# A change to a kernel

A Trainium2 kernel in raw Bass. Each change is traced through the code before it is run; then its result is given, and at the end why.

## The inputs

From the reference program:

~~~python
D_MODEL = 2048
BATCH = 1
SEQ = 256
DEPTH = 2
FFN_HIDDEN = ((8 * D_MODEL + 3 * 256 - 1) // (3 * 256)) * 256
SC_WIDTH = D_MODEL // 2
SC_KERNEL = 3
DN_HEADS = 8
DN_HEAD_DIM = 128
DN_WIDTH = DN_HEADS * DN_HEAD_DIM
DN_CONV = 4
DN_CHUNK = 64
HY_WIDTHS = [SC_WIDTH, SC_WIDTH, SC_WIDTH, 3 * DN_WIDTH, DN_WIDTH, DN_HEADS, DN_HEADS]
HY_COLS = sum(HY_WIDTHS)
NSA_HEADS = 16
NSA_KV_HEADS = 4
NSA_HEAD_DIM = 128
NSA_KV_WIDTH = NSA_KV_HEADS * NSA_HEAD_DIM
CMP_BLOCK = 32
CMP_STRIDE = 16
CMP_HIDDEN = 2 * NSA_HEAD_DIM
SEL_BLOCK = 64
N_SELECT = 16
WINDOW = 512
SEL_Q_BLOCK = 16
WIN_Q_BLOCK = 128
NSA_WIDTHS = [NSA_HEADS * NSA_HEAD_DIM] + [NSA_KV_WIDTH] * 6 + [3 * NSA_HEADS]
NSA_COLS = sum(NSA_WIDTHS)
ATTN_SCALE = NSA_HEAD_DIM ** -0.5
ROPE_THETA = 10000.0
LN_EPS = 1e-5
NORM_EPS = 1e-6
NEG_INF = -1e30
DEEPNORM_ALPHA = (2 * DEPTH) ** 0.25
DEEPNORM_BETA = (8 * DEPTH) ** -0.25
N_EVEN = (DEPTH + 1) // 2
N_ODD = DEPTH // 2
~~~

The reference program's inputs, by name, type and shape:

~~~text
x: float32 [1, 256, 2048]
positions: int32 [1, 256]
ln_mix_g: float32 [2, 2048]
ln_mix_b: float32 [2, 2048]
ln_ffn_g: float32 [2, 2048]
ln_ffn_b: float32 [2, 2048]
ffn_w_in: float32 [2, 2048, 11264]
ffn_w_out: float32 [2, 5632, 2048]
hy_w_in: float32 [1, 2048, 7184]
sc_conv_w: float32 [1, 3, 1024]
dn_conv_w: float32 [1, 4, 3072]
dn_a_log: float32 [1, 8]
dn_dt_bias: float32 [1, 8]
dn_norm_w: float32 [1, 128]
hy_w_out: float32 [1, 2048, 2048]
nsa_w_in: float32 [1, 2048, 5168]
cmp_pos_k: float32 [1, 32, 128]
cmp_w1_k: float32 [1, 4096, 256]
cmp_w2_k: float32 [1, 256, 128]
cmp_pos_v: float32 [1, 32, 128]
cmp_w1_v: float32 [1, 4096, 256]
cmp_w2_v: float32 [1, 256, 128]
nsa_w_out: float32 [1, 2048, 2048]
~~~

## The kernel

This version passes the check below. Parts that the changes do not touch are left out, as marked.

~~~python
from contextlib import ExitStack
import numpy as np
import concourse.bass as bass
from concourse import mybir
F32 = mybir.dt.float32
F32R = mybir.dt.float32r
I32 = mybir.dt.int32
ALU = mybir.AluOpType
ACT = mybir.ActivationFunctionType
AX = mybir.AxisListType
ds = bass.ds
P = 128
D = 2048
KT = D // P
# ... lines 15 to 17 left out
FFN = ((8 * D + 3 * 256 - 1) // (3 * 256)) * 256
FT = FFN // P
# ... lines 20 to 39 left out
RAW_SLOTS, HL_SLOTS = 4, 4
# ... lines 41 to 43 left out
def at(c, i=None, per=0):
    return c if i is None else i * per + c
class Plan:
    def __init__(self):
        self.slab, self.chunk = {}, {}
        s = c = 0
        for name, slabs, chunks in (
            ("qkv", 24, 6), ("ba", 1, 1), ("sc", 24, 6), ("z0", 4, 1), ("z1", 4, 1), ("out0", 16, 0),
            ("ffn0", 88, 22), ("fout0", FT, 0),
            ("vs", 4, 1), ("kc", 4, 1), ("gates", 1, 1), ("vc", 4, 1), ("w1", 8, 2), ("kv", 12, 3), ("q", 16, 4), ("out1", 16, 0),
            ("ffn1", 88, 22), ("fout1", FT, 0),
# ... lines 55 to 57 left out
def trunk(nc, x_in, positions, ln_mix_g, ln_mix_b, ln_ffn_g, ln_ffn_b, ffn_w_in, ffn_w_out,
# ... lines 59 to 62 left out
    S, C = plan.slab, plan.chunk
    ctx = ExitStack()
    with ctx:
# ... lines 66 to 68 left out
        def sb(name, shape, dt=F32, offset=None):
            size = 4 * int(np.prod(shape[1:]))
            if offset is None:
                offset = place[0]
                place[0] += (size + 31) // 32 * 32
            return nc.alloc_sbuf_tensor_at(name, shape, dt, offset=offset)
        raw = sb("raw", [P, RAW_SLOTS, 2048])
        w_hi = sb("w_hi", [P, HL_SLOTS, 1024], F32R)
        w_lo = sb("w_lo", [P, HL_SLOTS, 1024], F32R)
        xt_hi = sb("xt_hi", [P, KT, SEQ], F32R)
        xt_lo = sb("xt_lo", [P, KT, SEQ], F32R)
        x_at = place[0]
        x = sb("x", [P, NT, D])
        a_at = place[0]
        a_hi = sb("a_hi", [P, 4, SEQ], F32R)
        a_lo = sb("a_lo", [P, 4, SEQ], F32R)
        big_at = place[0]
        big = sb("big", [P, 12288])
        yt = sb("yt", [P, KT, SEQ])
        gb_at = place[0]
        gb = sb("gb", [P, 2, D])
        ident = sb("ident", [P, P])
        ones = sb("ones", [P, P])
        upper = sb("upper", [P, P])
        neg_lower = sb("neg_lower", [P, P])
        blk_mask = sb("blk_mask", [P, len(BLOCKS), P])
        on_blocks = sb("on_blocks", [P, 4, 2 * BASE])
        low_half = sb("low_half", [P, 6])
        lnT = sb("lnT", [P, 2, KT])
        stats = sb("stats", [P, NT, 4, 6])
        mv = sb("mv", [P, NT, 2])
        rstd = sb("rstd", [P, NT])
        nmr = sb("nmr", [P, NT])
        eps_ln = sb("eps_ln", [P, 1])
        eps_nm = sb("eps_nm", [P, 1])
        half_pi = sb("half_pi", [P, 1])
        sm = sb("sm", [P, 16, 16])
        misc_w = sb("misc_w", [P, 136])
# ... lines 107 to 122 left out
        dn_more = sb("dn_more", [P, 3, 2048], offset=x_at)
        row_more = sb("row_more", [P, SEQ + P], offset=a_at)
# ... lines 125 to 142 left out
        ba_out = yt[:, KT - 1, :]
        norm_sq, norm_q = (gb_flat[:, n:n + 512].rearrange("p (h d) -> p h d", h=4) for n in (3072, 3584))
        hT = big[:, 0:FT * SEQ].rearrange("p (f t) -> p f t", f=FT)
        yt_flat = yt[:, :, :].rearrange("p a t -> p (a t)")
        sg = yt_flat[:, 0:1024].rearrange("p (t n) -> p t n", t=NT)
        hid = yt_flat[:, 1024:2048].rearrange("p (t n) -> p t n", t=NT)
        used = 0
        qT = part(NH * SEQ, "p (h t) -> p h t", h=NH)
        ksT = part(2 * NG * SEQ, "p (b h t) -> p b h t", b=2, h=NG)
        gates_out = ksT[:, 0, 0, :]
        vs = part(2 * NT * 512, "p (b t n) -> p b t n", b=2, t=NT)
        kcT = part(2 * NG * SEQ, "p (b h t) -> p b h t", b=2, h=NG)
        kcmpT = part(64)
        vcmp = part(NG * DH, "p (g d) -> p g d", g=NG)
        w2 = part(2 * 2 * DH, "p (b k n) -> p b k n", b=2, k=2)
        neg_cmp = part(NT * NCMP, "p (t n) -> p t n", t=NT)
        ok_cmp = part(NT * NCMP, "p (t n) -> p t n", t=NT)
        cmp_h = yt_flat[:, 3840:3840 + CMPH]
        cmp_hT = part(128, "p (k n) -> p k n", k=2)
        neg_upper = part(2 * P, "p (a n) -> p a n", a=2)
        posT = part(2 * CMPB, "p (b l) -> p b l", b=2)
        rope_in = yt_flat[:, 0:1024].rearrange("p (t n) -> p t n", t=NT)
        rope_a = yt_flat[:, 1024:2048].rearrange("p (t n) -> p t n", t=NT)
        rope_b = yt_flat[:, 2048:3072].rearrange("p (t n) -> p t n", t=NT)
        cosb = yt_flat[:, 3072:3328].rearrange("p (t n) -> p t n", t=NT)
        sinb = yt_flat[:, 3328:3584].rearrange("p (t n) -> p t n", t=NT)
        cosc = yt_flat[:, 3584:3712]
        sinc = yt_flat[:, 3712:3840]
        blk_sum = yt_flat[:, 0:CMPB * NCG].rearrange("p (l r) -> p l r", l=CMPB)
        angle = yt_flat[:, 2048:2240].rearrange("p (a n) -> p a n", a=3)
        turns = yt_flat[:, 2240:2432].rearrange("p (a n) -> p a n", a=3)
        sc_more = sb("sc_more", [P, 2048], offset=a_at)
        sc_buf = [[base[:, 1024 * n:1024 * n + 1024] for n in range(2)] for base in (gb_flat, sc_more)]
        pT_buf = [gb_flat[:, 2048 + 1024 * n:3072 + 1024 * n].rearrange("p (k m) -> p k m", k=2) for n in range(2)]
        kc_flat = kcT.rearrange("p b h t -> p (b h t)")
        o_buf = kc_flat[:, 0:512].rearrange("p (h d) -> p h d", h=HPG)
        sc_cmp = [kc_flat[:, 512 + 64 * t:512 + 64 * t + HPG * NCMP].rearrange("p (h n) -> p h n", h=HPG) for t in range(NT)]
        pT_cmp = kc_flat[:, 640:1152]
        gates = sm[:, 8:14, :].rearrange("p a b -> p (a b)").rearrange("p (t n) -> p t n", t=NT)
        blk_n, blk_w = CMPB * NCG, CMPB * NCG + P - NCG
# ... lines 183 to 191 stand in the diff
        slab_in = [sem(f"slab_in{n}") for n in range(RAW_SLOTS)]
        first_in = [sem(f"first_in{n}") for n in range(RAW_SLOTS)]
        w_hi_ready, w_lo_ready = sem("w_hi_ready"), sem("w_lo_ready")
        half_used = sem("half_used")
        a_hi_ready, a_lo_ready = sem("a_hi_ready"), sem("a_lo_ready")
        pair_free = [sem(f"pair_free{n}") for n in range(2)]
        sp_ready = [sem(f"sp_ready{n}") for n in range(4)]
        sp_free = [sem(f"sp_free{n}") for n in range(4)]
        x_in_sem, xt_in, small_in, nsa_in, w2_in = sem("x_in_sem"), [sem(f"xt_in{q}") for q in range(8)], sem("small_in"), sem("nsa_in"), sem("w2_in")
        gb_in, out_done = sem("gb_in"), sem("out_done")
        consts, pool_chain, x_scaled = sem("consts"), sem("pool_chain"), sem("x_scaled")
        dve, act_done = sem("dve"), sem("act_done")
        var_ready, std_ready, nmr_ready, x_normed = sem("var_ready"), sem("std_ready"), sem("nmr_ready"), sem("x_normed")
        xt_hi_ready, xt_lo_ready = sem("xt_hi_ready"), sem("xt_lo_ready")
        stage_free, silu_done = sem("stage_free"), sem("silu_done")
        hT_ready = sem("hT_ready")
        bank_whole, xT_ready, yt_by_act, yt_by_dve = sem("bank_whole"), sem("xT_ready"), sem("yt_by_act"), sem("yt_by_dve")
        ident_ready, out_ready = sem("ident_ready"), sem("out_ready")
        out_by_pool = sem("out_by_pool")
        base_in_ready = sem("base_in_ready")
        gc_row_ready, gc_out, gc_in, beta_out, beta_in = sem("gc_row_ready"), sem("gc_out"), sem("gc_in"), sem("beta_out"), sem("beta_in")
        for_act, for_pe, from_act, gb_free = sem("for_act"), sem("for_pe"), sem("from_act"), sem("gb_free")
        block = ctx.enter_context(nc.Block())
        def pair(c):
            return bank[2 * (c % 2)], bank[2 * (c % 2) + 1]
        K, n_uses = {}, 0
        def uses(names):
            nonlocal n_uses
            for name in names:
                K[name] = n_uses
                n_uses += 1
        uses([("ba",)])
        uses([("norm", u) for u in range(8)])
        uses([("gc",)])
        uses([("ktok", hh) for hh in range(2)] + [("vtok", t, hh) for t in range(NT) for hh in range(2)])
# ... lines 227 to 237 left out
        uses([("o", 0, hh) for hh in range(2)] + [("v", 1, hh) for hh in range(2)] + [("o", 1, hh) for hh in range(2)])
        uses([("y", t, hh) for t in range(NT) for hh in range(2)])
        uses([("gates",), ("kh",), ("kcmp",), ("kcmpT",), ("vh",), ("vcmp",)])
        uses([("kv", b, a) for b in range(2) for a in range(2)])
        def scores_use(g, t):
            uses([("c", g, t)] + [("s", g, t, b, k) for b in range(2) for k in range(t + 1)])
        def probs_use(g, t):
            uses([("cT", g, t)] + [("pT", g, t, b, k) for b in range(2) for k in range(t + 1)])
        def outputs_use(g, t):
            uses([("co", g, t)] + [("po", g, t, b) for b in range(2)])
        uses([("q", a) for a in range(2)])
        scores_use(0, 0)
        for g in range(NG):
            scores_use(g, 1)
            if g:
                uses([("oT", g - 1, 1)])
            probs_use(g, 0)
            outputs_use(g, 0)
            uses([("oT", g, 0)])
            probs_use(g, 1)
            if g < NG - 1:
                uses([("q", 2 * g + 2 + a) for a in range(2)])
                scores_use(g + 1, 0)
            outputs_use(g, 1)
        uses([("oT", NG - 1, 1)])
        def softmax_row(t, n):
            return sm[:, (4 + n if t == 0 else 1 + n), :]
        def sp_bank(name):
            return bank[4 + K[name] % 4]
        def wait_sp(eng, name, i=None, per=0):
            eng.wait_ge(sp_ready[K[name] % 4], at(K[name] // 4 + 1, i, per // 4))
        HEAD = ("ffn0", "vs", "ffn1", "fout1")
        OUTER = (("out0", KT), ("fout0", FT), ("out1", KT), ("fout1", FT))
        TAIL = 3
        EARLY = {"out0": KT // 2, "out1": KT - HPG}
        def acc_bank(n, t, c):
# ... lines 274 to 293 stand in the diff
            return slice(4 * q, 4 * q + 4), slice(t * P, (t + 1) * P)
        def turn_no(n, t, q):
            return 8 * n + 4 * t + q + 1
        def wait_sp_read(eng, name):
            eng.wait_ge(sp_free[K[name] % 4], K[name] // 4 + 1)
        chunk_end = {}
        for name, m in (("ba", 0), ("z0", 1), ("z1", 1), ("qkv", 6), ("sc", 6), ("ffn0", 22), ("vs", 1), ("gates", 0), ("kc", 1), ("vc", 1), ("w1", 2),
                        ("kv", 3), ("q", 4), ("ffn1", 22)):
            for n in range(m or 1):
                chunk_end[C[name] + n] = 2 * S[name] + (8 * (n + 1) if m else 2)
        FP, n_fp = {}, 0
        def hands(names):
            nonlocal n_fp
            for name in names:
                n_fp += 1
                FP[name] = n_fp
        hands([("g",)])
        hands([("base", t, hh) for t, hh in units])
        for n in range(1, len(BLOCKS)):
            hands([("m", t, n, hh) for t, hh in units])
        for name in ("rhs", "on"):
            hands([(name, t, hh) for t in range(NT) for hh in range(2)])
        hands([("blocks", b) for b in range(2)] + [("keys",)] + [("rope", b) for b in ("ks", "kw", 0)] + [("probs", 0, 0)])
        for g in range(NG):
            hands([("heads", g, 0), ("probs", g, 1)] + [("rope", g + 1)] * (g < NG - 1) + [("heads", g, 1)]
                  + [("probs", g + 1, 0)] * (g < NG - 1))
        FA, n_fa = {("rope", 0): 26}, 26
        def told(names):
            nonlocal n_fa
            for name in names:
                n_fa += 1
                FA[name] = n_fa
        told([("scores", 0, 0, b) for b in range(3)])
        for g in range(NG):
            told([("scores", g, 1, b) for b in range(3)])
# ... lines 329 to 333 left out
        def _(sp):
            def slab(s, src, view, i=None, per=0):
                if s >= RAW_SLOTS:
                    sp.wait_ge(w_lo_ready, at(2 * (s - RAW_SLOTS) + 2, i, 2 * per))
# ... lines 338 to 340 left out
            def cols(w, quad, col):
                return w[quad * 512:(quad + 1) * 512, col].rearrange("(k p) n -> p k n", p=P)
            def small(name, w):
                lo = w.shape[-1] - P
                slab(S[name], w[:, lo:lo + P].rearrange("(k p) n -> p k n", p=P),
                     lambda v: v.rearrange("p (k n) -> p k n", k=KT))
            def chunk(s, w, col, i=None, per=0):
                for quad in range(4):
                    slab(s + quad, cols(w, quad, col), as_in, i, per)
# ... lines 350 to 353 left out
            def ffn(name, layer):
# ... lines 355 to 360 left out
                outer("fout" + name[-1], ffn_w_out[layer], FT)
            w = hy_w_in[0]
            for p in range(8):
                quad, hf = divmod(p, 2)
                v = slice(2 * p, 2 * p + 2)
                sp.dma_start(yt[:, v, :], x_by_feature[:, v, :]).then_inc(xt_in[p], 16)
                sp.dma_start(as_in(raw[:, quad, :])[:, 2 * hf:2 * hf + 2, :], cols(w, quad, slice(3 * SC, 3 * SC + CH))[:, 2 * hf:2 * hf + 2, :])\
                  .then_inc((slab_in if hf else first_in)[quad], 16)
# ... lines 369 to 373 left out
            for j in range(2):
                for n, lo in enumerate((SC, 2 * SC, 0)):
# ... lines 376 to 378 left out
            def early_outer(name, w):
# ... lines 380 to 384 left out
                for k in range(EARLY[name], KT):
# ... lines 386 to 388 left out
            if stop != "l0":
                w = nsa_w_in[0]
                chunk(S["vs"], w, slice(3072 + CH, 3072 + 2 * CH))
                for b, name in enumerate(("kc", "vc")):
# ... lines 393 to 395 left out
                for b, w1 in enumerate((cmp_w1_k, cmp_w1_v)):
# ... lines 397 to 399 left out
                for n, col in enumerate((0, 2, 3)):
# ... lines 401 to 403 left out
                early_outer("out1", nsa_w_out[0])
# ... lines 405 to 412 left out
        def _(pool):
# ... lines 414 to 430 left out
            for n, b in enumerate(BLOCKS):
# ... lines 432 to 450 left out
            def layer_norm(n, g, b):
# ... lines 452 to 457 left out
                for a, v in enumerate((g, b)):
# ... lines 459 to 470 left out
            if stop != "l0":
# ... lines 472 to 477 left out
                for t in range(NT):
                    pool.dma_start(misc_w[:, 64 + t:65 + t].bitcast(I32), positions[0][t * P:(t + 1) * P].rearrange("(p a) -> p a", a=1)).then_inc(nsa_in, 16)
                pool.dma_start(misc_w[0:NCG, 66:67].bitcast(I32), end_positions).then_inc(nsa_in, 16)
                pool.dma_start(misc_w[:, 0:64], bcast(inv_freq, DH // 2)).then_inc(nsa_in, 16)
                for b, p in enumerate((cmp_pos_k, cmp_pos_v)):
                    pool.dma_start(posT[:, b, :], p).then_inc(nsa_in, 16)
            layer_norm(1, ln_ffn_g[0], ln_ffn_b[0])
            if stop != "l0":
                pool.wait_ge(x_scaled, 2 * NT)
                for b, w in enumerate((cmp_w2_k, cmp_w2_v)):
                    pool.dma_start(w2[:, b, :, :], w[0].rearrange("(k p) n -> p k n", p=P)).then_inc(w2_in, 16)
                layer_norm(2, ln_mix_g[1], ln_mix_b[1])
                layer_norm(3, ln_ffn_g[1], ln_ffn_b[1])
                pool.wait_ge(gb_in, 48 * 4)
                cols = slice(D // 2, D)
                v = x[:, 0, cols]
                pool.wait_ge(x_normed, 3 * 4 + 1)
                pool.wait_ge(out_ready, 1)
                own(pool.tensor_tensor(v, v, gb[:, 0, cols], ALU.mult))
                pool.tensor_tensor(v, v, gb[:, 1, cols], ALU.add).then_inc(out_by_pool, 1)
        total_slabs = S["vs"] if stop == "l0" else S["fout1"] + FT
        LEAD = 3
        A0 = {"out0": 0, "fout0": KT, "out1": KT + FT, "fout1": 2 * KT + FT}
        def half_of(h):
            return raw[:, h // 2 % RAW_SLOTS, h % 2 * 1024:h % 2 * 1024 + 1024]
        def outer_src(name):
            return hT if name[0] == "f" else qT if name == "out1" else yt
        @block.scalar
        def _(act):
            h_next = [0]
            def halves(count, i=None, per=0):
                for _ in range(count):
                    h = h_next[0]
                    if h >= 2 * total_slabs:
                        return
                    if h < 2 * RAW_SLOTS:
# ... lines 514 to 521 stand in the diff
                with act.Fori(0, n) as i:
                    body(i)
                h_next[0] += (n - 1) * per_halves
            def chunk_in(c, i=None, per=0):
                act.wait_ge(half_used, at(chunk_end[c], i, 16 * per))
                return pair(c)
            def early_split(name, kt):
                act.wait_ge(half_used, 2 * S[name])
                if name == "out1":
                    for t in range(NT):
                        wait_sp_read(act, ("oT", kt // HPG, t))
                act.activation(xt_hi[:, kt, :], outer_src(name)[:, kt, :], ACT.Copy).then_inc(a_hi_ready, 1)
            def late_halves(name, n):
                for kt in range(EARLY[name]):
                    if kt < n - EARLY[name]:
                        early_split(name, EARLY[name] + kt)
                    halves(1)
                for kt in range(EARLY[name], n):
                    halves(2 if kt < n - 2 else n - 1 - kt)
            def outer(name, n):
                src = outer_src(name)
                def split(kt, i=None):
                    act.wait_ge(half_used, at(2 * (S[name] + kt) - 6, i, 8))
                    col = kt if i is None else ds(i * 4 + kt, 1)
                    s_ = src[:, col, :]
                    act.activation(a_hi[:, kt % 4, :], s_, ACT.Copy).then_inc(a_hi_ready, 1)
                def quad(kt, i=None):
                    for j in range(4):
                        if kt + j + 2 < n:
                            split(kt + j + 2, i)
                        halves(2 if kt + j < n - 2 or i is not None else 0, i, 8)
                layer = int(name[-1])
                act.wait_ge(hT_ready, PAIRS * layer + 1)
                for kt in range(2):
                    split(kt)
                halves(3)
                act.wait_ge(hT_ready, PAIRS * (layer + 1) - 1)
                loop_over(n // 4 - 2, 8, lambda i: quad(0, i))
                act.wait_ge(hT_ready, PAIRS * (layer + 1))
                quad(n - 8)
                quad(n - 4)
            def root(n, t):
                act.wait_ge(var_ready, NT * n + t + 1)
                act.activation(rstd[:, t:t + 1], mv[:, t, 1:2], ACT.Sqrt, bias=eps_ln[:, :]).then_inc(std_ready, 1)
            def normalise(n, t):
                act.wait_ge(nmr_ready, NT * n + t + 1)
                for c in range(2):
                    v = x[:, t, c * D // 2:(c + 1) * D // 2]
                    act.activation(v, v, ACT.Identity, bias=nmr[:, t:t + 1], scale=rstd[:, t:t + 1]).then_inc(x_normed, 1)
            def turned_y(n, t, q):
                tok = feature(t, q)[1]
                act.wait_ge(xT_ready, turn_no(n, t, q))
                src = turned_bank(n, t, q)
                for a in range(4):
                    kt = 4 * q + a
                    ins = act.activation(yt[:, kt, tok], src[:, a * P:(a + 1) * P], ACT.Identity,
                                         bias=lnT[:, 1, kt:kt + 1], scale=lnT[:, 0, kt:kt + 1])
                ins.then_inc(yt_by_act, 1)
            def turned_hi(n, t, q):
                kts, tok = feature(t, q)
                if (t, q) in Y_BY_DVE:
                    act.wait_ge(yt_by_dve, len(Y_BY_DVE) * n + Y_BY_DVE.index((t, q)) + 1)
                else:
# ... lines 585 to 599 stand in the diff
                turned_y(n, 0, 3)
                turned_hi(n, 0, 3)
                root(n, 1)
                normalise(n, 1)
                halves(2)
# ... lines 605 to 611 stand in the diff
            def ffn(layer):
                c0 = C[f"ffn{layer}"]
                def gate(c, n, i=None):
                    b = chunk_in(c, i, 2)
                    if n:
                        act.wait_ge(pair_free[(c - 1) % 2], at((c - 1) // 2 + 1, i, 2))
                    for t in range(NT):
                        ins = act.activation(sg[:, t, :], b[t][:, :], ACT.Silu)
                    ins.then_inc(pair_free[c % 2], 1)
                halves(3)
                gate(c0, 0)
                halves(8)
                def body(i):
                    for n in range(2):
                        halves(8, i, 32)
                        gate(c0 + 2 + 2 * n, 1 + n, i)
                        halves(8, i, 32)
                loop_over(4, 32, body)
                for n in range(PAIRS - 2, PAIRS):
                    halves(8)
                    gate(c0 + 2 * n, n)
                    halves(8 if n < PAIRS - 1 else 6)
                outer(f"fout{layer}", FT)
            def last_cols(name, n):
                return sp_bank(name)[:, 0:SEQ].rearrange("p (t m) -> p t m", t=NT)[:, :, P - n:]
            for p in range(8):
                act.wait_ge(xt_in[p], 16)
                act.activation(xt_hi[:, 2 * p:2 * p + 2, :], yt[:, 2 * p:2 * p + 2, :], ACT.Copy).then_inc(xt_hi_ready, 1)
                halves(1)
            def qkv_turn(k, i=None):
                for j in range(2):
                    halves(LEAD if k + j == 0 else 8, i, 16)
                    c = C["qkv"] + 2 * k + j
                    b = chunk_in(c, i, 1)
                    act.wait_ge(stage_free, at(2 * k + j + 1, i, 2))
# ... lines 647 to 651 left out
            loop_over(2, 16, lambda i: qkv_turn(1, i))
# ... lines 653 to 728 left out
            for n, (t, hh) in enumerate(units):
# ... lines 730 to 732 left out
            for n, (t, hh) in enumerate(units):
# ... lines 734 to 784 left out
            late_halves("out0", KT)
# ... lines 786 to 806 left out
            for n, kv in enumerate(("kc", "vc")):
# ... lines 808 to 886 left out
            for g in range(NG):
# ... lines 888 to 893 left out
                if g == NG - 1:
                    for kt in range(8, EARLY["out1"]):
                        early_split("out1", kt)
# ... lines 897 to 899 left out
                if g == NG - 2:
                    for kt in range(4):
                        early_split("out1", kt)
# ... lines 903 to 905 left out
                if g == NG - 2:
                    for kt in range(4, 8):
                        early_split("out1", kt)
# ... lines 909 to 913 left out
            late_halves("out1", KT)
# ... lines 915 to 922 left out
        def _(dv):
            h_next = [0]
            n_own, n_pe, n_act = [0], [0], [0]
            def own(ins, i=None, per=0):
                n_own[0] += 1
                ins.then_inc(dve, 1)
                dv.wait_ge(dve, at(n_own[0], i, per))
# ... lines 930 to 940 left out
            def halves(count, i=None, per=0):
                for _ in range(count):
                    h = h_next[0]
                    if h >= 2 * total_slabs:
                        return
                    hi, lo = weights_of(h)
                    dv.wait_ge(w_hi_ready, at(h + 1, i, per))
                    dv.tensor_tensor(lo, half_of(h), hi.bitcast(F32), ALU.subtract).then_inc(w_lo_ready, 1)
                    h_next[0] += 1
            def loop_over(n, per_halves, body, per_own=0):
                o = n_own[0]
                with dv.Fori(0, n) as i:
                    body(i)
                assert n_own[0] == o + per_own
                n_own[0] += (n - 1) * per_own
                h_next[0] += (n - 1) * per_halves
            def chunk_in(c, i=None, per=0):
                dv.wait_ge(half_used, at(chunk_end[c], i, 16 * per))
                return pair(c)
            def chunk_staged(c, i=None, per=0):
                dv.wait_ge(pair_free[c % 2], at(c // 2 + 1, i, per))
            def bc(ap, n):
                return ap.unsqueeze(1).to_broadcast([ap.shape[0], n, ap.shape[-1]])
            def over(ap, n):
                return ap.unsqueeze(2).to_broadcast([ap.shape[0], ap.shape[1], n])
            def early_split(name, kt):
                dv.wait_ge(a_hi_ready, A0[name] + kt + 1)
                dv.tensor_tensor(xt_lo[:, kt, :], outer_src(name)[:, kt, :], xt_hi[:, kt, :].bitcast(F32), ALU.subtract)\
                  .then_inc(a_lo_ready, 1)
            def late_halves(name, n):
                for kt in range(EARLY[name]):
                    if kt < n - EARLY[name]:
                        early_split(name, EARLY[name] + kt)
                    halves(1)
                for kt in range(EARLY[name], n):
                    halves(2 if kt < n - 2 else n - 1 - kt)
            def outer(name, n, between, turn):
                src = outer_src(name)
                def split(kt, i=None):
                    dv.wait_ge(a_hi_ready, at(A0[name] + kt + 1, i, 4))
                    col = kt if i is None else ds(i * 4 + kt, 1)
                    s_ = src[:, col, :]
                    dv.tensor_tensor(a_lo[:, kt % 4, :], s_, a_hi[:, kt % 4, :].bitcast(F32), ALU.subtract)\
                      .then_inc(a_lo_ready, 1)
                def quad(kt, i=None, turn=None):
                    for j in range(4):
                        if kt + j + 2 < n:
                            split(kt + j + 2, i)
                        for k in range(2 if kt + j < n - 2 or i is not None else 0):
                            halves(1, i, 8)
                            if turn:
                                turn(4 * j + 2 * k)
                                turn(4 * j + 2 * k + 1)
                for kt in range(2):
# ... lines 995 to 1001 stand in the diff
                    dv.wait_ge(bank_whole, 7 * n + 4 * t + c + 1)
                else:
                    dv.wait_ge(half_used, 2 * (S[("out0", "fout0", "out1", "fout1")[n]] + (FT if n % 2 else KT)))
                v = x[:, t, c * CH:(c + 1) * CH]
                own(dv.scalar_tensor_tensor(v, v, ALPHA, acc_bank(n, t, c)[:, :], ALU.mult, ALU.add))
                ins = dv.bn_stats(stats[:, t, c, :], v)
                if c == 3:
                    own(ins)
                    dv.bn_aggr(mv[:, t, :], stats[:, t, :, :].rearrange("p c s -> p (c s)")).then_inc(var_ready, 1)
            def inverse(n, t):
                dv.wait_ge(std_ready, NT * n + t + 1)
                own(dv.reciprocal(rstd[:, t:t + 1], rstd[:, t:t + 1]))
            def scale(n, t):
                inverse(n, t)
                dv.scalar_tensor_tensor(nmr[:, t:t + 1], mv[:, t, 0:1], -1.0, rstd[:, t:t + 1], ALU.mult, ALU.mult)\
                  .then_inc(nmr_ready, 1)
            def turned_y(n, t, q):
                tok = feature(t, q)[1]
                dv.wait_ge(xT_ready, turn_no(n, t, q))
                src = turned_bank(n, t, q)
                for a in range(4):
                    kt = 4 * q + a
                    ins = dv.tensor_scalar(yt[:, kt, tok], src[:, a * P:(a + 1) * P], lnT[:, 0, kt:kt + 1], lnT[:, 1, kt:kt + 1],
                                           ALU.mult, ALU.add)
                ins.then_inc(yt_by_dve, 1)
            def turned_lo(n, t, q):
                kts, tok = feature(t, q)
                dv.wait_ge(xt_hi_ready, 8 + turn_no(n, t, q))
                dv.tensor_tensor(xt_lo[:, kts, tok], yt[:, kts, tok], xt_hi[:, kts, tok].bitcast(F32), ALU.subtract)\
                  .then_inc(xt_lo_ready, 1)
            def first_moments(n):
                if n:
                    dv.wait_ge(x_scaled, NT * n)
                else:
                    dv.wait_ge(x_in_sem, 16 * NT)
# ... lines 1037 to 1054 stand in the diff
                halves(1)
# ... lines 1056 to 1062 stand in the diff
                turned_lo(n, 1, 2)
                turned_lo(n, 1, 3)
            def residual(n, j):
                t, c = j // 2, j % 2
                v, w = x[:, t, c * D // 2:(c + 1) * D // 2], slice(c * D // 2, (c + 1) * D // 2)
                own(dv.tensor_tensor(v, v, gb[:, 0, w], ALU.mult))
                ins = dv.tensor_tensor(v, v, gb[:, 1, w], ALU.add)
                if c:
                    ins.then_inc(x_scaled, 1)
            def result(t, cols):
                v = x[:, t, cols]
                own(dv.scalar_tensor_tensor(v, v, mv[:, t, 0:1], gb[:, 0, cols], ALU.subtract, ALU.mult))
                dv.scalar_tensor_tensor(v, v, rstd[:, t:t + 1], gb[:, 1, cols], ALU.mult, ALU.add).then_inc(out_ready, 1)
            def last_ln(n):
                first_moments(n)
                dv.wait_ge(gb_in, 48 * (n + 1))
                scale(n, 0)
                result(0, slice(0, D // 2))
                for c in range(4):
                    moments(n, 1, c)
                inverse(n, 1)
                for c in range(4):
                    result(1, slice(c * CH, (c + 1) * CH))
            def ffn(layer):
                c0 = C[f"ffn{layer}"]
                def up(n):
                    c = c0 + 2 * n + 1
                    chunk_staged(c - 1)
                    b = chunk_in(c)
                    if n:
                        dv.wait_ge(hT_ready, PAIRS * layer + n)
                    for t in range(NT):
                        ins = dv.tensor_tensor(hid[:, t, :], b[t][:, :], sg[:, t, :], ALU.mult)
                    ins.then_inc(pair_free[c % 2], 1)
                def turn(n, k):
# ... lines 1098 to 1124 left out
                outer(f"fout{layer}", FT, last_up, lambda k: turn(PAIRS - 1, k))
# ... lines 1126 to 1136 left out
            def conv(dst, src, w, taps, i=None, per=0, per_halves=0):
                for tap in range(taps):
# ... lines 1139 to 1145 left out
                    if tap < taps - 1:
                        own(ins, i, per)
# ... lines 1148 to 1150 left out
            def qkv_turn(k, i=None):
                for j in range(2):
# ... lines 1153 to 1155 left out
                    def w(f, tap):
                        n = 32 * k + 16 * j + 4 * f + tap
                        return misc_w[:, n:n + 1] if i is None else misc_w[:, ds(i * 32 + n, 1)]
                    f0 = 8 * k + 4 * j
                    conv(qkvT[:, f0:f0 + 4, :] if i is None else qkvT[:, ds(i * 8 + f0, 4), :], conv_in[:, j, :, :], w, DNK, i, 6, 16)
            qkv_turn(0)
            loop_over(2, 16, lambda i: qkv_turn(1, i), per_own=6)
# ... lines 1163 to 1174 left out
            def halves_and_units(m, first=5):
                halves(first)
# ... lines 1177 to 1362 left out
            late_halves("out0", KT)
# ... lines 1364 to 1495 left out
            def branches(g, t):
# ... lines 1497 to 1499 left out
                for b, name in enumerate((("co", g, t), ("po", g, t, 0), ("po", g, t, 1))):
# ... lines 1501 to 1520 left out
            for g in range(NG):
# ... lines 1522 to 1526 left out
                if g == NG - 1:
                    for kt in range(8, EARLY["out1"]):
                        early_split("out1", kt)
                halves(2)
                if g == NG - 2:
                    for kt in range(2):
                        early_split("out1", kt)
                if g < NG - 1:
                    rope(C["q"] + g + 1)
                if g == NG - 2:
                    for kt in range(2, 4):
                        early_split("out1", kt)
                halves(1)
                if g == NG - 2:
                    for kt in range(4, 8):
                        early_split("out1", kt)
# ... lines 1543 to 1552 left out
            late_halves("out1", KT)
# ... lines 1554 to 1557 left out
        def _(pe):
            n_pe = [0]
            def sp_use(name, i=None, per=0):
                k = K[name]
                if k >= 4:
                    pe.wait_ge(sp_free[k % 4], at(k // 4, i, per // 4))
# ... lines 1564 to 1568 left out
            def used(ins, h=None):
                ins.then_inc(half_used, 1)
# ... lines 1571 to 1574 left out
            def half_in_chunk(s, quad, hf, b, by_token, i=None, per=0):
                h = 2 * (s + quad) + hf
                pe.wait_ge(w_lo_ready, at(h + 1, i, 2 * per))
                for kk in range(2):
                    kt = 4 * quad + 2 * hf + kk
                    cols = slice(kk * CH, (kk + 1) * CH)
                    hi, lo = (w[:, cols] for w in weights_of(h))
                    if by_token:
                        for t in range(NT):
                            v = slice(t * P, (t + 1) * P)
                            ins = passes(b[t][:, :], xt_hi[:, kt, v], xt_lo[:, kt, v], hi, lo, kt == 0, kt == KT - 1)
                    else:
                        for f in range(4):
                            v = slice(f * P, (f + 1) * P)
                            ins = passes(b[f // 2][:, f % 2 * SEQ:(f % 2 + 1) * SEQ], hi[:, v], lo[:, v],
                                         xt_hi[:, kt, :], xt_lo[:, kt, :], kt == 0 and f % 2 == 0, kt == KT - 1, True)
                used(ins)
            def slab_in_chunk(s, quad, b, by_token, i, per, m, after):
                for hf in range(2):
                    if m is not None:
                        pe.wait_ge(xt_lo_ready, 2 * quad + hf + 1)
                    half_in_chunk(s, quad, hf, b, by_token, i, per)
                    if 2 * quad + hf + 1 in (after or {}):
                        after[2 * quad + hf + 1]()
            def chunk(s, c, by_token, i=None, per=0, between=None, m=None, after=None):
                if c >= 2:
                    pe.wait_ge(pair_free[c % 2], at(c // 2, i, per // 2))
# ... lines 1602 to 1604 left out
                for quad in range(4):
                    slab_in_chunk(s, quad, b, by_token, i, 4 * per, m, after)
            def small(s, c):
# ... lines 1608 to 1610 left out
                for hf in range(2):
                    h = 2 * s + hf
                    pe.wait_ge(w_lo_ready, h + 1)
                    for kk in range(KT // 2):
                        kt = hf * (KT // 2) + kk
                        cols = slice(kk * P, (kk + 1) * P)
                        ins = passes(b[:, 0:SEQ], w_hi[:, h % HL_SLOTS, cols], w_lo[:, h % HL_SLOTS, cols],
                                     xt_hi[:, kt, :], xt_lo[:, kt, :], kt == 0, kt == KT - 1)
# ... lines 1619 to 1625 left out
            def outer(name, n):
                c = chunks_before[name]
                norm = [o[0] for o in OUTER].index(name)
                pe.wait_ge(a_lo_ready, A0[name] + 1)
# ... lines 1630 to 1638 left out
                ins.then_inc(half_used, 2)
# ... lines 1640 to 1650 left out
            def outer_tile(name, norm, kt, tokens, i=None):
                pe.wait_ge(a_lo_ready, at(A0[name] + kt + 1, i, 4))
                hi, lo = act_tile(name, kt)
                for hf in range(2):
                    h = 2 * (S[name] + kt) + hf
                    pe.wait_ge(w_lo_ready, at(h + 1, i, 8))
# ... lines 1657 to 1663 left out
            def outer_tail(name, norm, n):
                h0 = 2 * (S[name] + n - 2)
                for t in range(NT):
                    v = slice(t * P, (t + 1) * P)
                    outer_tile(name, norm, n - TAIL, [t])
                    for c in range(4):
                        hf, cols = c // 2, slice(c % 2 * CH, (c % 2 + 1) * CH)
                        for k in range(2):
# ... lines 1672 to 1674 left out
                            pe.wait_ge(a_lo_ready, A0[name] + kt + 1)
                            w = [part_[:, cols] for part_ in weights_of(h)]
                            ins = passes(acc_bank(norm, t, c)[:, :], hi[:, v], lo[:, v], *w, False, k == 1)
                            if t and c == 1 and k == 0:
                                ins.then_inc(half_used, 1)
                            if t and c == 3:
                                ins.then_inc(half_used, 1 if k else 2)
                        if 4 * t + c < 7:
                            ins.then_inc(bank_whole, 1)
                        if t and norm < 3:
                            for q in {1: (0, 1), 2: (2,)}.get(c, ()):
# ... lines 1686 to 1698 left out
            def head(n):
                s, b = S[HEAD[n]], pair(C[HEAD[n]])
                def tokens_of(t, quad):
                    pe.wait_ge(xt_lo_ready, 8 + turn_no(n, t, quad))
                    for hf in range(2):
                        h = 2 * (s + quad) + hf
                        pe.wait_ge(w_lo_ready, h + 1)
                        for kk in range(2):
                            kt, v = 4 * quad + 2 * hf + kk, slice(t * P, (t + 1) * P)
                            w = [part_[:, kk * CH:(kk + 1) * CH] for part_ in weights_of(h)]
                            ins = passes(b[t][:, :], xt_hi[:, kt, v], xt_lo[:, kt, v], *w, kt == 0, kt == KT - 1)
                        if t:
                            used(ins)
                        elif hf == 0 and quad >= 2:
                            x_tile_T(n, 1, 2 * quad - 4)
                            x_tile_T(n, 1, 2 * quad - 3)
                x_tile_T(n, 0, 3)
                for t in range(NT):
                    for quad in range(4):
                        tokens_of(t, quad)
            def ffn(layer):
# ... lines 1720 to 1726 left out
                outer(f"fout{layer}", FT)
            chunks_before = {"out0": C["ffn0"], "fout0": C["vs"], "out1": C["ffn1"], "fout1": C["fout1"]}
# ... lines 1729 to 1756 left out
            def transposes(name, srcs, rows=P):
                b = sp_use(name)
                for h, src in enumerate(srcs):
# ... lines 1760 to 1812 left out
            def out_halves(count, norm=0, name="out0"):
                for _ in range(count):
                    col, kt = divmod(n_out[0], EARLY[name])
                    h = 2 * S[name] + n_out[0]
                    pe.wait_ge(a_lo_ready, A0[name] + kt + 1)
# ... lines 1818 to 1867 left out
            late_outer("out0", KT, 0)
# ... lines 1869 to 1906 left out
            for b_ in range(2):
# ... lines 1908 to 1912 left out
                for q in range(8):
                    h = 2 * (S["w1"] + 4 * b_) + q
                    pe.wait_ge(w_lo_ready, h + 1)
                    for ll in range(4):
                        l = 4 * q + ll
                        cols, v = slice(ll * CMPH, (ll + 1) * CMPH), slice(l * NCG, l * NCG + P)
                        ins = passes(b[:, 0:CMPH], blk_hi[b_][:, v], blk_lo[b_][:, v], w_hi[:, h % HL_SLOTS, cols],
                                     w_lo[:, h % HL_SLOTS, cols], l == 0, l == CMPB - 1)
# ... lines 1921 to 1925 left out
            def heads_T(names):
                for a, name in enumerate(names):
# ... lines 1928 to 1938 left out
            def first():
# ... lines 1940 to 1945 left out
            chunk(S["kv"], C["kv"], True, between=first)
# ... lines 1947 to 2001 left out
            def fill(count):
                for _ in range(count):
# ... lines 2004 to 2010 left out
                    else:
# ... lines 2012 to 2014 left out
                        out_halves(1, 2, "out1")
# ... lines 2016 to 2042 left out
            out_halves(EARLY["out1"], 2, "out1")
            late_outer("out1", KT, 2)
# ... lines 2045 to 2048 left out
def kernel(**inputs):
# ... lines 2050 to 2070 left out
    give("ln_by_feature_dram", np.stack([np.stack([np.asarray(v).reshape(KT, P).T for v in n], 1) for n in norms], 1))
# ... lines 2072 to 2079 left out
~~~

## The check

Each version is built for the chip and then run in the instruction-level simulator with its race detector on. The run must end, and the outputs must be finite and agree with the reference within bounds. A version can fail by a data race, a semaphore race, a deadlock, NaN or inf, wrong values, a read of memory that it has not written, or a refusal by the build. The simulator fills memory that was never written with NaN and refuses most reads of bytes that still belong to an earlier tile. The race detector takes semaphore waits and drains, with what follows from them, as order. Queue order serves between TensorE's matmuls and transposes, except in the row-tile case below; on another engine it does not order a compute instruction's write after an earlier compute instruction's read, whatever the distance. It also counts as data races, when nothing orders them, two engines on one PSUM bank and 32-partition quadrant, reads included; two matmuls from different row tiles of one tiling mode into one bank and quadrant; and two Pool instructions in which different Q7 cores both read or both write the same 16 partitions, the cores being counted from each operand's start partition. A wait on an engine's compute instruction covers its earlier compute instructions. Most reads of SBUF or PSUM bytes last written under another tensor's name are refused, padding included.

## Change 1, to the kernel above

~~~diff
--- before.py
+++ after.py
@@ -183,9 +183,10 @@
         blk_at = (gb_at, big_at)
         blk_hi = [sb(f"blk_hi{b}", [P, blk_w], F32R, offset=blk_at[b]) for b in range(2)]
         blk_lo = [sb(f"blk_lo{b}", [P, blk_w], F32R, offset=blk_at[b] + 4 * D) for b in range(2)]
-        spare_at = (big_at, big_at + 4 * 4096)
-        spare_hi = [sb(f"spare_hi{n}", [P, 4, 1024], F32R, offset=spare_at[n]) for n in range(2)]
-        spare_lo = [sb(f"spare_lo{n}", [P, 4, 1024], F32R, offset=spare_at[n] + 4 * 4096) for n in range(2)]
+        SLOT = 4 * 2048
+        spare_at = [big_at + SLOT * k for k in range(6)] + [a_at]
+        spare_hi = [sb(f"spare_hi{k}", [P, 1024], F32R, offset=v) for k, v in enumerate(spare_at)]
+        spare_lo = [sb(f"spare_lo{k}", [P, 1024], F32R, offset=v + SLOT // 2) for k, v in enumerate(spare_at)]
         bank = [ctx.enter_context(nc.psum_tensor(f"bank{n}", [P, 512], F32)) for n in range(8)]
         def pair(c):
             return bank[2 * (c % 2)], bank[2 * (c % 2) + 1]
@@ -274,20 +275,25 @@
             return pair(C[HEAD[n]] + t)[c] if c < 2 else bank[4 + 2 * t + c - 2]
         def turned_bank(n, t, q):
             return acc_bank(n, 1, q) if t else acc_bank(n, 0, (2, 3, 1, 2)[q])
-        spared = {}
+        SPARES = ((0, 1, 2, 3, 4, 6), (0, 1, 2, 3, 4), (2, 3, 4, 5, 6, 0, 1), (0, 1, 2, 3))
+        spared, before_in_slot = {}, {}
         for n, (name, kts) in enumerate(OUTER):
-            for p in range(16):
-                spared[2 * (S[name] + kts) - (4 if n % 2 else 5) + p] = (int(n == 2), p)
+            lot, first = len(SPARES[n]), 2 * (S[name] + kts) - 6
+            for p in range(2 * (lot + HL_SLOTS)):
+                if p % (lot + HL_SLOTS) < lot and first + p < 2 * (S[name] + kts) + 8:
+                    spared[first + p] = SPARES[n][p % (lot + HL_SLOTS)]
+                    before_in_slot[first + p] = first + p - lot - HL_SLOTS if p >= lot else None
+        last_in = {}
+        for h in range(2 * (S["fout1"] + FT)):
+            if h not in spared:
+                before_in_slot[h] = last_in.get(h % HL_SLOTS)
+                last_in[h % HL_SLOTS] = h
         def weights_of(h):
-            where, p = spared.get(h, (0, 4))
-            if p // 4 in (0, 2):
-                return spare_hi[where][:, p % 4, :], spare_lo[where][:, p % 4, :]
+            if h in spared:
+                return spare_hi[spared[h]][:, :], spare_lo[spared[h]][:, :]
             return w_hi[:, h % HL_SLOTS, :], w_lo[:, h % HL_SLOTS, :]
-        def slot_before(h):
-            if h in spared:
-                return h - 8 if spared[h][1] >= 4 else None
-            return h - HL_SLOTS if h >= HL_SLOTS else None
         PAIRS = FFN // CH
+        AHEAD = (4, 3, 5)
         Y_BY_DVE = ((0, 0), (1, 0), (1, 2))
         Y_BY_ACT = ((0, 1), (0, 2), (0, 3), (1, 1), (1, 3))
         def feature(t, q):
@@ -514,8 +520,8 @@
                         act.wait_ge((slab_in if h % 2 else first_in)[h // 2], 16)
                     elif h % 2 == 0:
                         act.wait_ge(slab_in[h // 2 % RAW_SLOTS], at(16 * (h // 2 // RAW_SLOTS + 1), i, 2 * per))
-                    if slot_before(h) is not None:
-                        act.wait_ge(half_used, at(slot_before(h) + 1, i, per))
+                    if before_in_slot[h] is not None:
+                        act.wait_ge(half_used, at(before_in_slot[h] + 1, i, per))
                     act.activation(weights_of(h)[0], half_of(h), ACT.Copy).then_inc(w_hi_ready, 1)
                     h_next[0] += 1
             def loop_over(n, per_halves, body):
@@ -585,15 +591,16 @@
                     act.wait_ge(yt_by_act, len(Y_BY_ACT) * n + Y_BY_ACT.index((t, q)) + 1)
                 act.activation(xt_hi[:, kts, tok], yt[:, kts, tok], ACT.Copy).then_inc(xt_hi_ready, 1)
             def ln(n):
-                halves(2)
+                if n:
+                    act.wait_ge(a_lo_ready, A0["fout0"] + 40 if n == 1 else A0["out1"] + KT)
+                halves(AHEAD[n])
                 root(n, 0)
                 normalise(n, 0)
-                halves(1)
                 act.wait_ge(gb_in, 48 * (n + 1))
                 turned_y(n, 0, 1)
                 turned_hi(n, 0, 0)
                 turned_hi(n, 0, 1)
-                halves(1)
+                halves(1 if n == 1 else 0)
                 turned_y(n, 0, 2)
                 turned_hi(n, 0, 2)
                 halves(1)
@@ -605,7 +612,7 @@
                 turned_y(n, 1, 1)
                 turned_hi(n, 1, 0)
                 turned_hi(n, 1, 1)
-                halves(1)
+                halves(0 if n == 2 else 1)
                 turned_y(n, 1, 3)
                 turned_hi(n, 1, 2)
                 turned_hi(n, 1, 3)
@@ -995,7 +1002,8 @@
                     split(kt)
                 between()
                 quad(0, None, turn)
-                loop_over(n // 4 - 2, 8, lambda i: quad(4, i))
+                loop_over(n // 4 - 3, 8, lambda i: quad(4, i))
+                quad(n - 8)
                 quad(n - 4)
             def moments(n, t, c):
                 if 4 * t + c < 7:
@@ -1037,18 +1045,17 @@
                 for c in range(4):
                     moments(n, 0, c)
             def ln(n):
-                halves(2)
+                halves(AHEAD[n])
                 first_moments(n)
                 scale(n, 0)
                 moments(n, 1, 0)
-                halves(1)
                 dv.wait_ge(gb_in, 48 * (n + 1))
                 turned_y(n, 0, 0)
                 moments(n, 1, 1)
                 turned_lo(n, 0, 0)
                 turned_lo(n, 0, 1)
                 moments(n, 1, 2)
-                halves(1)
+                halves(1 if n == 1 else 0)
                 moments(n, 1, 3)
                 turned_lo(n, 0, 2)
                 scale(n, 1)
@@ -1056,7 +1063,7 @@
                 turned_lo(n, 0, 3)
                 halves(1)
                 turned_y(n, 1, 0)
-                halves(2)
+                halves(1 if n == 2 else 2)
                 turned_lo(n, 1, 0)
                 turned_lo(n, 1, 1)
                 turned_y(n, 1, 2)
~~~

### Trace

1. Hunks in diff order.
   - Spare area: two blocks of four become seven 8192-byte slots, `big_at + SLOT*k` for k = 0..5, and `a_at`.
   - `spared`, `before_in_slot`, `weights_of`, `AHEAD`: which half of a slab sits in which slot, and which half it displaces.
   - Act `halves`: the wait on `half_used` now uses `before_in_slot`.
   - Act `ln`: new wait on `a_lo_ready`; halves moved.
   - DVE `outer`: loop one trip shorter, plus `quad(n - 8)`.
   - DVE `ln`: halves moved.

2. Bytes. `big` is 12288 floats, 49152 bytes = 6 slots exactly. `a_hi` and `a_lo` are 4096 bytes each, so slot 6 covers exactly both. Nothing new is allocated beyond existing tensors. Each slot has hi at +0 and lo at +4096, 1024 F32R each, the old shape. Closed.

3. Numbers. FFN = 5632, FT = 44, PAIRS = 11. S: out0 57, ffn0 73, fout0 161, vs 205, out1 254, ffn1 270, fout1 358. Ends in halves: 146, 410, 540, 804.
   - n=0: 140..145 in slots 0,1,2,3,4,6; 146..149 regular; 150..153 in slots 0..3, displacing 140..143.
   - n=1: 404..408 in slots 0..4; 409..412 regular; 413..417 in slots 0..4, displacing 404..408.
   - n=2: 534..540 in slots 2,3,4,5,6,0,1; 541..544 regular; 545..547 in slots 2,3,4, displacing 534..536.
   - n=3: 798..801 in slots 0..3; 802, 803 regular; later entries never exist.

4. Regular slots by `last_in[h % 4]`: 146→138, 147→139, 148→136, 149→137; 154→146. For n=1: 409→401, 410→402, 411→403, 412→400, 418→410, 421→409. For n=2: 541→533, 542→530, 543→531, 544→532, 548→544, 549→541. Each is the true last occupant. Closed.

5. Do loops bake a spared or irregular half into the first trip? In the ffn after ln(0), Act does 154..156, 157..164, then loops from 165, where the predecessor is h-4. Count: 154 + 3 + 8 + 128 + 30 = 323, then `halves(3)` gives 326. Act's `loop_over(n // 4 - 2...)` covers 326..397, then 398..405 and 406..409, all straight code. DVE does 334..405 in the old loop, which would hold 404 and 405, now spared; the new 8 trips end at 397 and `quad(36)` takes 398..405. Splits: `quad(36)` gives 38..41, what trip i=8 of `quad(4, i)` gave. PE handles kt 41 (404, 405) in `outer_tail` through `n - TAIL`; its loop lines are left out, but the tail owns everything from `first`. Same in fout1: 798 is kt 41. Closed.

6. Half counts in ln. Act: n=0 4+0+1+2+1 = 8; n=1 3+1+1+2+1 = 8; n=2 5+0+1+2+0 = 8. DVE: 4+0+1+1+2, 3+1+1+1+2, 5+0+1+1+1, all 8. The old sums were 8. Closed.

7. Does fout0 overwrite live `hT`? Slot k covers tiles 8k..8k+7. The tightest is half 408 into slot 4, tiles 32..39. Act issues it after `split(43)`, which waited `half_used >= 2*(161+43)-6` = 402. That means PE used halves 400 and 401, kt 39, and PE had waited for `a_lo_ready` of tile 39; DVE's `split(39)` had waited on `a_hi_ready`. Reads on both Act and DVE are therefore ordered by semaphores before the write. Halves 406 and 407 (tiles 16..31) follow a wait of 400. Tiles 40..43 are in slot 5, unused here. DVE's lo write follows `w_hi_ready`. Closed by the wait in `split`.

8. Does out1 overwrite `qT`, its own source? Slot 0 holds heads 0..7 and takes half 539; slot 1 holds heads 8..15 and takes 540. `late_halves` adds 17 halves ending at 540, so it starts at 523, with `early_split` 12..15 beside 523..526. Half 533 waited for half 529 used, so `w_lo_ready >= 530`, which comes after all DVE splits. Half 540 also follows the new `A0["out1"] + KT` wait. Slots 2..6 (`ksT`, `vs`, `kcT`, masks and small parts, `sc_more`) are attention data; PE uses 520..531 after attention through the final `out_halves(EARLY["out1"], ...)`, and half 534 is behind the wait on 529. Closed.

9. Does out0 hit DeltaNet data in big[8192:10240] or `row_more` in slot 6? The users are left out. Half 140 is behind half 139's wait of 136; PE's use of 135 needs `w_lo_ready` 136. `late_halves("out0")` starts at 125 and takes splits 8..15 beside 125..132, after the y values are complete, so PE and DVE work before it is covered. Constants for layer 1 loaded early (`posT`, masks) lie above float 11264, in slot 5, which n=0 and n=1 do not use.

10. Reuse after the norms. `vs` is slot 3 of n=1 (half 416), staged after the whole chunk, count 418. `kcT` is slot 4 (417), written later still. `a_hi` is next written in fout0 behind a wait of 316 or more, long after half 145; half 538 is likewise behind fout1's split waits. `hT` in ffn1 is written after 540+16 halves. `hT` and `a_hi` are rewritten under their own names before being read. Closed.

11. Tail accounting. Halves 142..145 are released as +1 at t=1, c=1, k=0 (count 143), +2 at c=3, k=0 (145), +1 (146). Half 153 displaces 143 and waits 144, met only at 145, when 143 has been used. Half 152 waits 143, met once 142 is used. Half 547 waits 537, met once 536 is used. Closed.

12. Deadlock? The early halves before `root` wait at most for: n=0 140; n=1 404 and 56 in `a_lo_ready`; n=2 534. All precede the tail's last slabs and depend on no norm result. Half 413 waits 405, released with kt 41, before any `x_tile_T` wait. SP's refill for half 544 (slab 272) wants `w_lo_ready` 538, already given.

13. PE head, n=0: quads 0 and 1 need 146..149, then 150, `x_tile_T` (1,0) and (1,1), 151, 152, (1,2) and (1,3), 153. DVE gives 150 and 151 before `turned_y(1,0)`, then 152 and 153; Act reaches 153 after `turned_hi(1,1)`, which needs only tiles (1,0) and (1,1). For n=2 the T after half 544 is served by `halves(5)`; 546 and 547 come from Act in `halves(2)` before `turned_y(1,1)`. n=1 is like the old order with looser waits. No cycle.

14. Weighing. The riskiest new access is half 408 over `hT` tile 39, closed by `split(43)`'s wait of 402; next is slot 4 and slot 6 in out0, whose earlier users are unseen but stand behind the wait of 136. No fault was found; a pass is forecast.

Verdict before the run: it passes the check (chance of passing: 88 in 100).

### Result

The version passed the check. It also gave the right result on a Trainium2 chip.

## Why change 1 passed

A near version failed with a data race:

~~~text
RaceCondition: Single-core race (core 0)
WRITE(w_lo_51) without proper synchronization with prior op READ(w_lo_51) which is PE instruction #6298, but this WRITE is only synchronized with PE instructions through #6293.
Prior Instruction I-11387 :  PE Matmult out=[dt.float32@bank0_set:[[512, 128], [1, 512]]] in=[dt.float32r@w_lo_51_set:[[4096, 128], [1, 512]], dt.float32r@a_hi_55_set+896:[[1024, 128], [1, 128]]] start_tensor_calc=False stop_tensor_calc=False tile_size=(128, 128) tile_position=(0, 0) 
[cut]
~~~

From that version to this one:

~~~diff
--- before.py
+++ after.py
@@ -1003,5 +1003,6 @@
                 between()
                 quad(0, None, turn)
-                loop_over(n // 4 - 2, 8, lambda i: quad(4, i))
+                loop_over(n // 4 - 3, 8, lambda i: quad(4, i))
+                quad(n - 8)
                 quad(n - 4)
             def moments(n, t, c):
~~~

The riskiest spot is the hand-over to spare slots at half 404. `weights_of(h)` runs in Python, so a `Fori` body keeps the buffers of its first trip.

In fout0, DVE's `quad(4, i)` starts at half 334. Nine trips would run to 405, although 404 and 405 are spared. The last trip would address `w_lo` slots 0 and 1 instead of `spare_lo`. Act reaches those halves in straight code, where `before_in_slot[404]` is None. `split(41)` just before it waits only for `half_used` 398. The strongest earlier guard is half 403's wait for `half_used` 400, which covers PE's use of halves up to 399, so nothing orders DVE's slot 0 write after PE's use of half 400.

The near version's message fits. PE reads `w_lo` at offset 0, slot 0, with `a_hi` offset 896 = 3*256+128: a tile whose number is 3 modulo 4, second token tile. Tile 39, whose first half is 400, is such a tile. The edit changes the destinations of only halves 404 and 405 in fout0, and 798 and 799 in fout1. Of these only half 404's old destination is slot 0, so the unsynchronised write is half 404's. The message names the buffer and the read, not the half.

`loop_over(n // 4 - 3, ...)` ends at 397, and `quad(n - 8)` emits 398..405 unrolled with the right destinations. The binding rule comes from the code. The race rule comes from the message and the stated check.

The trace in hindsight. The forecast was right. Step 5 decided it: it asked whether a loop bakes in a spared half, found 404 and 405 inside DVE's old last trip, and closed this with the shorter loop plus `quad(36)`. Step 12 leaves out the new wait of 76 on `a_lo_ready` for n=2, which the splits in `late_halves` meet. Step 5 inferred PE's loop bound from `outer_tail`, because the loop lines are left out; steps 8 to 10 rested partly on unseen attention, DeltaNet and staging code. The pass settles, for the simulator, the doubts about slots 4 and 6 in out0 and about the order in `head`. The separate chip run gave the right result.

To carry over. When a change gives some indices a different buffer chosen at build time, find each engine's runtime-loop range and confirm that no trip contains such an index. Check also that the waits match the buffer which that trip really addresses.
